# Second layer norm: order of the mean and variance steps on ScalarE and VectorE, and the split of the centring with GpSimd

A Trainium2 kernel in raw Bass, reviewed for correctness before it was run.

## The reference

~~~python
import math
import jax, jax.numpy as jnp
from jax import lax
import numpy as np
D_MODEL = 1024
BATCH = 1
SEQ = 256
DEPTH = 2
DEC_BATCH = 8
DEC_SEQ = 1
PAST_LEN = 2048
PAGE_SIZE = 128
MIX_WIDTH = D_MODEL
HG_WIDTH = 3 * D_MODEL // 8
HG_DK = 64
HG_DV = 64
HG_HEADS = HG_WIDTH // HG_DV
RET_WIDTH = 3 * D_MODEL // 8
RET_DV = 64
RET_HEADS = RET_WIDTH // RET_DV
RET_DK = RET_DV // 2
RET_QK = RET_HEADS * RET_DK
S5_WIDTH = MIX_WIDTH - HG_WIDTH - RET_WIDTH
S5_GROUP = 16
S5_GROUPS = S5_WIDTH // S5_GROUP
S5_STATE = 64
D_FF = 4 * D_MODEL
IN_WIDTH = 4 * HG_WIDTH + 2 * RET_QK + 2 * RET_WIDTH + S5_WIDTH
CHUNK = 16
ROPE_BASE = 10000.0
EPS = 1e-5
ALPHA = (2.0 * DEPTH) ** 0.25
BETA = (8.0 * DEPTH) ** -0.25
kernel_name = "hymba_hgrn2_retnet_s5_deepnorm_step"
def _layer_norm(x, w, b):
    xf = x.astype(jnp.float32)
    mu = jnp.mean(xf, -1, keepdims=True)
    var = jnp.mean(jnp.square(xf - mu), -1, keepdims=True)
    return ((xf - mu) * lax.rsqrt(var + EPS) * w + b).astype(x.dtype)
def _rotary(x, pos):
    half = x.shape[-1] // 2
    inv = ROPE_BASE ** (-jnp.arange(half, dtype=jnp.float32) / half)
    ang = pos[:, None] * inv[None, :]
    cos = jnp.cos(ang)[:, None, :]
    sin = jnp.sin(ang)[:, None, :]
    x1, x2 = x[..., :half], x[..., half:]
    return jnp.concatenate([x1 * cos - x2 * sin, x1 * sin + x2 * cos], axis=-1)
def _chunked_gated_linear(q, k, v, log_f, s0):
    bsz, t, h, _ = q.shape
    dv = v.shape[-1]
    q, k, v, log_f = [a.astype(jnp.float32) for a in (q, k, v, log_f)]
    pad = (-t) % CHUNK
    if pad:
        cfg = ((0, 0), (0, pad), (0, 0), (0, 0))
        q, k, v, log_f = [jnp.pad(a, cfg) for a in (q, k, v, log_f)]
    n = (t + pad) // CHUNK
    def chunks(a):
        return a.reshape(bsz, n, CHUNK, h, a.shape[-1])
    q, k, v, log_f = chunks(q), chunks(k), chunks(v), chunks(log_f)
    b = jnp.cumsum(log_f, axis=2)
    causal = jnp.tril(jnp.ones((CHUNK, CHUNK), dtype=bool))[None, None, :, :, None, None]
    diff = b[:, :, :, None] - b[:, :, None, :]
    rel = jnp.where(causal, jnp.exp(jnp.where(causal, diff, 0.0)), 0.0)
    scores = jnp.einsum('bntshk,bnthk,bnshk->bnhts', rel, q, k)
    o_intra = jnp.einsum('bnhts,bnshv->bnthv', scores, v)
    q_dec = q * jnp.exp(b)
    k_dec = k * jnp.exp(b[:, :, -1:] - b)
    chunk_decay = jnp.exp(b[:, :, -1])
    def step(state, inp):
        qd, kd, vc, cd = inp
        o = jnp.einsum('bthk,bhkv->bthv', qd, state)
        state = cd[..., None] * state + jnp.einsum('bshk,bshv->bhkv', kd, vc)
        return state, o
    xs = tuple(jnp.moveaxis(a, 1, 0) for a in (q_dec, k_dec, v, chunk_decay))
    s_final, o_inter = lax.scan(step, s0.astype(jnp.float32), xs)
    o = o_intra + jnp.moveaxis(o_inter, 0, 1)
    o = o.reshape(bsz, n * CHUNK, h, dv)[:, :t]
    return o, s_final.astype(s0.dtype)
def _s5_combine(e1, e2):
    a1r, a1i, b1r, b1i = e1
    a2r, a2i, b2r, b2i = e2
    return (a2r * a1r - a2i * a1i,
            a2r * a1i + a2i * a1r,
            a2r * b1r - a2i * b1i + b2r,
            a2r * b1i + a2i * b1r + b2i)
def _s5_scan(u, log_dt, a_re, a_im, b_re, b_im, c_re, c_im, d, x0_re, x0_im):
    bsz, t, _ = u.shape
    f32 = jnp.float32
    uf = u.astype(f32).reshape(bsz, t, S5_GROUPS, S5_GROUP)
    a_re, a_im = a_re.astype(f32), a_im.astype(f32)
    dt = jnp.exp(log_dt.astype(f32))[:, None]
    mag = jnp.exp(dt * a_re)
    ab_re = mag * jnp.cos(dt * a_im)
    ab_im = mag * jnp.sin(dt * a_im)
    den = a_re * a_re + a_im * a_im
    nr = ab_re - 1.0
    g_re = (nr * a_re + ab_im * a_im) / den
    g_im = (ab_im * a_re - nr * a_im) / den
    b_re, b_im = b_re.astype(f32), b_im.astype(f32)
    bb_re = g_re[..., None] * b_re - g_im[..., None] * b_im
    bb_im = g_re[..., None] * b_im + g_im[..., None] * b_re
    bu_re = jnp.einsum('btgc,gnc->btgn', uf, bb_re)
    bu_im = jnp.einsum('btgc,gnc->btgn', uf, bb_im)
    x0r, x0i = x0_re.astype(f32), x0_im.astype(f32)
    bu_re = bu_re.at[:, 0].add(ab_re * x0r - ab_im * x0i)
    bu_im = bu_im.at[:, 0].add(ab_re * x0i + ab_im * x0r)
    ar = jnp.broadcast_to(ab_re, bu_re.shape)
    ai = jnp.broadcast_to(ab_im, bu_re.shape)
    _, _, xr, xi = lax.associative_scan(_s5_combine, (ar, ai, bu_re, bu_im), axis=1)
    y = (jnp.einsum('gcn,btgn->btgc', c_re.astype(f32), xr)
         - jnp.einsum('gcn,btgn->btgc', c_im.astype(f32), xi))
    y = y.reshape(bsz, t, S5_WIDTH) + d * uf.reshape(bsz, t, S5_WIDTH)
    return y, xr[:, -1].astype(x0_re.dtype), xi[:, -1].astype(x0_im.dtype)
def _layer(x, pos, s_hg, s_rt, s_re, s_im, w_in, lb, hg_norm_w, ret_norm_w,
           s5_log_dt, s5_a_re, s5_a_im, s5_b_re, s5_b_im, s5_c_re, s5_c_im, s5_d,
           s5_glu_w, s5_glu_b, w_out, ln1_w, ln1_b, w_up, w_down, ln2_w, ln2_b):
    f32 = jnp.float32
    bsz, t, _ = x.shape
    proj = jnp.einsum('btd,de->bte', x, w_in)
    sizes = [HG_WIDTH] * 4 + [RET_QK] * 2 + [RET_WIDTH] * 2 + [S5_WIDTH]
    cuts = [int(c) for c in np.cumsum(sizes)[:-1]]
    hq, hf, hi, hg, rq, rk, rv, rg, su = jnp.split(proj, cuts, axis=-1)
    def heads(a, nh):
        return a.reshape(bsz, t, nh, -1)
    lbf = lb.astype(f32)
    zf = hf.astype(f32)
    f_gate = lbf + (1.0 - lbf) * jax.nn.sigmoid(zf)
    log_f = jnp.log(f_gate)
    k_hg = (1.0 - lbf) * jax.nn.sigmoid(-zf)
    o_hg, s_hg_new = _chunked_gated_linear(heads(jax.nn.silu(hq), HG_HEADS), heads(k_hg, HG_HEADS),
                                           heads(hi, HG_HEADS), heads(log_f, HG_HEADS), s_hg)
    o_hg = o_hg * lax.rsqrt(jnp.mean(jnp.square(o_hg), -1, keepdims=True) + EPS)
    o_hg = o_hg * hg_norm_w * jax.nn.silu(heads(hg, HG_HEADS).astype(f32))
    o_hg = o_hg.reshape(bsz, t, HG_WIDTH)
    q_r = _rotary(heads(rq, RET_HEADS).astype(f32), pos)
    k_r = _rotary(heads(rk, RET_HEADS).astype(f32), pos) * (RET_DK ** -0.5)
    log_gamma = jnp.log1p(-jnp.exp2(-5.0 - jnp.arange(RET_HEADS, dtype=f32)))
    log_f_r = jnp.broadcast_to(log_gamma[:, None], (bsz, t, RET_HEADS, RET_DK))
    o_rt, s_rt_new = _chunked_gated_linear(q_r, k_r, heads(rv, RET_HEADS), log_f_r, s_rt)
    mu = jnp.mean(o_rt, -1, keepdims=True)
    var = jnp.mean(jnp.square(o_rt - mu), -1, keepdims=True)
    o_rt = (o_rt - mu) * lax.rsqrt(var + EPS) * ret_norm_w.reshape(RET_HEADS, RET_DV)
    o_rt = o_rt * jax.nn.silu(heads(rg, RET_HEADS).astype(f32))
    o_rt = o_rt.reshape(bsz, t, RET_WIDTH)
    y5, s_re_new, s_im_new = _s5_scan(su, s5_log_dt, s5_a_re, s5_a_im, s5_b_re, s5_b_im,
                                      s5_c_re, s5_c_im, s5_d, s_re, s_im)
    y5 = jax.nn.gelu(y5)
    y5 = y5 * jax.nn.sigmoid(y5 @ s5_glu_w + s5_glu_b)
    mixed = jnp.concatenate([o_hg, o_rt, y5], axis=-1).astype(x.dtype) @ w_out
    x = _layer_norm(ALPHA * x + mixed, ln1_w, ln1_b)
    ff = jnp.square(jax.nn.relu(x @ w_up)) @ w_down
    x = _layer_norm(ALPHA * x + ff, ln2_w, ln2_b)
    return x, s_hg_new, s_rt_new, s_re_new, s_im_new
def setup_inputs(seed: int = 0) -> dict:
    key = jax.random.key(seed)
    ks = jax.random.split(key, 32)
    f32 = jnp.float32
    def nrm(k, shape, scale):
        return scale * jax.random.normal(k, shape, f32)
    n_idx = jnp.arange(S5_STATE, dtype=f32)
    return {
        "x_prompt": nrm(ks[0], (BATCH, SEQ, D_MODEL), 1.0),
        "x_sample": nrm(ks[1], (DEC_BATCH, DEC_SEQ, D_MODEL), 1.0),
        "state_hgrn": nrm(ks[2], (DEPTH, DEC_BATCH, HG_HEADS, HG_DK, HG_DV), 0.3),
        "state_ret": nrm(ks[3], (DEPTH, DEC_BATCH, RET_HEADS, RET_DK, RET_DV), 1.0),
        "state_s5_re": nrm(ks[4], (DEPTH, DEC_BATCH, S5_GROUPS, S5_STATE), 0.3),
        "state_s5_im": nrm(ks[5], (DEPTH, DEC_BATCH, S5_GROUPS, S5_STATE), 0.3),
        "w_in": nrm(ks[6], (DEPTH, D_MODEL, IN_WIDTH), D_MODEL ** -0.5),
        "hgrn_lb_logits": nrm(ks[7], (DEPTH, HG_WIDTH), 0.1),
        "hgrn_norm_w": 1.0 + nrm(ks[8], (DEPTH, HG_DV), 0.02),
        "ret_norm_w": 1.0 + nrm(ks[9], (DEPTH, RET_WIDTH), 0.02),
        "s5_log_dt": jax.random.uniform(ks[10], (DEPTH, S5_GROUPS), f32, math.log(1e-3), math.log(1e-1)),
        "s5_a_re": -0.5 + nrm(ks[11], (DEPTH, S5_GROUPS, S5_STATE), 0.01),
        "s5_a_im": math.pi * n_idx + nrm(ks[12], (DEPTH, S5_GROUPS, S5_STATE), 0.01),
        "s5_b_re": nrm(ks[13], (DEPTH, S5_GROUPS, S5_STATE, S5_GROUP), (2 * S5_GROUP) ** -0.5),
        "s5_b_im": nrm(ks[14], (DEPTH, S5_GROUPS, S5_STATE, S5_GROUP), (2 * S5_GROUP) ** -0.5),
        "s5_c_re": nrm(ks[15], (DEPTH, S5_GROUPS, S5_GROUP, S5_STATE), (2 * S5_STATE) ** -0.5),
        "s5_c_im": nrm(ks[16], (DEPTH, S5_GROUPS, S5_GROUP, S5_STATE), (2 * S5_STATE) ** -0.5),
        "s5_d": nrm(ks[17], (DEPTH, S5_WIDTH), 0.5),
        "s5_glu_w": nrm(ks[18], (DEPTH, S5_WIDTH, S5_WIDTH), S5_WIDTH ** -0.5),
        "s5_glu_b": nrm(ks[19], (DEPTH, S5_WIDTH), 0.01),
        "w_out": nrm(ks[20], (DEPTH, MIX_WIDTH, D_MODEL), BETA * MIX_WIDTH ** -0.5),
        "ln1_w": 1.0 + nrm(ks[21], (DEPTH, D_MODEL), 0.02),
        "ln1_b": nrm(ks[22], (DEPTH, D_MODEL), 0.02),
        "w_up": nrm(ks[23], (DEPTH, D_MODEL, D_FF), D_MODEL ** -0.5),
        "w_down": nrm(ks[24], (DEPTH, D_FF, D_MODEL), BETA * D_FF ** -0.5),
        "ln2_w": 1.0 + nrm(ks[25], (DEPTH, D_MODEL), 0.02),
        "ln2_b": nrm(ks[26], (DEPTH, D_MODEL), 0.02),
    }
def reference(x_prompt, x_sample, state_hgrn, state_ret, state_s5_re, state_s5_im,
              w_in, hgrn_lb_logits, hgrn_norm_w, ret_norm_w, s5_log_dt, s5_a_re, s5_a_im,
              s5_b_re, s5_b_im, s5_c_re, s5_c_im, s5_d, s5_glu_w, s5_glu_b, w_out,
              ln1_w, ln1_b, w_up, w_down, ln2_w, ln2_b):
    f32 = jnp.float32
    lb_prob = jax.nn.softmax(hgrn_lb_logits.astype(f32), axis=0)
    lower_bounds = jnp.cumsum(lb_prob, axis=0) - lb_prob[0:1]
    bp, tp, _ = x_prompt.shape
    pos_p = jnp.arange(tp, dtype=f32)
    pos_s = PAST_LEN + jnp.arange(x_sample.shape[1], dtype=f32)
    zero_hg = jnp.zeros((bp, HG_HEADS, HG_DK, HG_DV), f32)
    zero_rt = jnp.zeros((bp, RET_HEADS, RET_DK, RET_DV), f32)
    zero_s5 = jnp.zeros((bp, S5_GROUPS, S5_STATE), f32)
    yp, ys = x_prompt, x_sample
    hg_p, rt_p, re_p, im_p = [], [], [], []
    hg_s, rt_s, re_s, im_s = [], [], [], []
    for l in range(DEPTH):
        params = (w_in[l], lower_bounds[l], hgrn_norm_w[l], ret_norm_w[l], s5_log_dt[l],
                  s5_a_re[l], s5_a_im[l], s5_b_re[l], s5_b_im[l], s5_c_re[l], s5_c_im[l],
                  s5_d[l], s5_glu_w[l], s5_glu_b[l], w_out[l], ln1_w[l], ln1_b[l],
                  w_up[l], w_down[l], ln2_w[l], ln2_b[l])
        yp, a, b, c, d = _layer(yp, pos_p, zero_hg, zero_rt, zero_s5, zero_s5, *params)
        ys, e, f, g, h = _layer(ys, pos_s, state_hgrn[l], state_ret[l], state_s5_re[l],
                                state_s5_im[l], *params)
        hg_p.append(a); rt_p.append(b); re_p.append(c); im_p.append(d)
        hg_s.append(e); rt_s.append(f); re_s.append(g); im_s.append(h)
    new_hgrn_prompt = jnp.stack(hg_p)
    new_ret_prompt = jnp.stack(rt_p)
    new_s5_re_prompt = jnp.stack(re_p)
    new_s5_im_prompt = jnp.stack(im_p)
    new_hgrn_sample = jnp.stack(hg_s)
    new_ret_sample = jnp.stack(rt_s)
    new_s5_re_sample = jnp.stack(re_s)
    new_s5_im_sample = jnp.stack(im_s)
    return (yp, ys, new_hgrn_prompt, new_ret_prompt, new_s5_re_prompt, new_s5_im_prompt,
            new_hgrn_sample, new_ret_sample, new_s5_re_sample, new_s5_im_sample)
_drawn_inputs = setup_inputs
def setup_inputs(seed=0):
    import zlib
    import numpy as np
    out = dict(_drawn_inputs(seed))
    spreads = {}
    factors = {'hgrn_norm_w': 8.0,
     'ret_norm_w': 8.0,
     's5_a_re': 4.826,
     's5_c_re': 3.554,
     's5_c_im': 3.551,
     's5_glu_w': 7.285,
     's5_glu_b': 8.0}
    for name, (base, spread) in spreads.items():
        noise = np.random.default_rng([zlib.crc32(name.encode()), seed]).standard_normal(out[name].shape)
        drawn = base * np.exp(spread * noise) if base else spread * noise
        out[name] = __import__('jax').numpy.asarray(drawn.astype(out[name].dtype))
    for name, factor in factors.items():
        out[name] = (out[name] * factor).astype(out[name].dtype)
    return out
~~~

## The kernel before

This version passed the check below.

Parts that the change does not touch are left out, as marked.

~~~python
from contextlib import ExitStack
import numpy as np
import concourse.bass as bass
from concourse import mybir
ALU = mybir.AluOpType
ACT = mybir.ActivationFunctionType
F32 = mybir.dt.float32
F32R = mybir.dt.float32r
U8 = mybir.dt.uint8
DEPTH = 2
D_MODEL = 1024
SEQ = 256
NSAMP = 8
PAST_LEN = 2048
T = SEQ + NSAMP
KT = D_MODEL // 128
HEADS = 6
DV = 64
HG_FT = HEADS * DV // 128
RET_DK = 32
S5_TILES = 8
FF_TILES = 32
EPS = 1e-5
ALPHA = (2.0 * DEPTH) ** 0.25
LEVELS = 8
S5_STEP = 4
S5_CHUNKS = SEQ // S5_STEP
ROPE_BASE = 10000.0
GELU_C0 = 2.0 * (2.0 / np.pi) ** 0.5
GELU_C1 = GELU_C0 * 0.044715
SU, HF, HQ, HI, RQ, RK, RV, HGT, RG = 0, 2, 5, 8, 11, 13, 15, 18, 21
N_IN = 24
OUT0 = N_IN
UP_A = OUT0 + KT
DOWN_A = UP_A + FF_TILES // 2
UP_B = DOWN_A + 2 * KT
DOWN_B = UP_B + FF_TILES // 2
N_CHUNKS = DOWN_B + 2 * KT
FF_HALF = FF_TILES // 2
CHUNK = 8 * 128
RAW_SLOTS = 3
SPLIT_SLOTS = 3
AHEAD = 2
STREAM_BANKS = 3
# ... lines 45 to 52 left out
N_TILES = tile_index(N_CHUNKS - 1) + 1
PV = {}
# ... lines 55 to 59 left out
N_PV = _at
CV = {}
# ... lines 62 to 66 left out
N_CV = _at
MATS = 512 + 512 + 512 + 512
PLAN = [{c: [] for c in range(N_CHUNKS)} for _ in range(DEPTH)]
# ... lines 70 to 73 left out
LATER = (2, 0)
FIRST_LEVEL = (9, 8)
TABLES_AT = DOWN_B
TABLE_PIECES = [UP_A + 4, UP_A + 8] + [DOWN_A + _c for _c in (2, 4, 5, 6, 8, 9, 10, 12, 13, 14)] + [UP_B + _c for _c in range(1, 15)]
WIDE = T + 2
PIECES = (2, 3, 3, 2, 2, 2, 2, 2, 2)
TABLE_STEPS = len(PIECES)
FIRST_UNITS = 10
ROT_AT = 4
# ... lines 83 to 85 left out
    _plan(S5_FROM[_l], ("s5_sel",), layers=(_l,))
    _plan(S5_FROM[_l] + 1, ("s5_in", 0), layers=(_l,))
    _plan(S5_FROM[_l] + 2, ("s5_in", 1), layers=(_l,))
    _plan((14, 5)[_l], ("s5_in_sample",), layers=(_l,))
for _l in range(DEPTH):
    _s = LATER[_l]
    _plan(FIRST_LEVEL[_l] - 1, ("hg_first", 0), ("hg_first", 1), layers=(_l,))
    _plan(FIRST_LEVEL[_l], ("hg_first", 2), layers=(_l,))
    for _r in range(1, 7):
        _plan(8 + _s + _r, *[("hg_level", _r, _h) for _h in range(2)], layers=(_l,))
    _plan(11, ("tr_hi", 0), ("tr_hi", 1), ("tr_hi_sample",), ("tr_hk_sample",), layers=(_l,))
    _plan((14, 5)[_l], ("s5_out", 0), layers=(_l,))
    _plan((15, 6)[_l], ("s5_out", 1), layers=(_l,))
    _plan((15, 7)[_l], ("s5_out_sample",), layers=(_l,))
    for _f in range(3):
        _plan(13 + _s + _f, ("hg_kv", _f), layers=(_l,))
    _plan((18, 10)[_l], ("glu", 0), ("glu", 1), layers=(_l,))
    _plan(15 + _s, ("hg_far", 0), ("hg_far", 1), layers=(_l,))
    _plan(16, ("tr_rk", 0), ("tr_rk", 1), ("ret_score", 0), ("ret_score", 1), layers=(_l,))
    _plan(16 + _s, ("tr_hkd", 0), ("tr_hkd", 1), layers=(_l,))
    _plan(17, ("ret_score", 2), ("ret_score", 3), layers=(_l,))
    _plan(18, ("tr_rv_sample",), ("tr_rk_sample",), ("tr_rv", 0), ("tr_rv", 1), ("ret_score", 4), ("ret_score", 5), layers=(_l,))
    _plan(17 + _s, ("hg_o_sample",), ("hg_o", 0), ("hg_o", 1), ("hg_o", 2), ("hg_state",), layers=(_l,))
    _plan(19 + _s, ("hg_ms",), layers=(_l,))
    if _l:
        _plan(21, ("hg_rs", 0), ("hg_rs", 1), ("hg_rs", 2), layers=(_l,))
_plan(20, ("ret_kv", 0), ("ret_kv", 1), ("ret_o", 0), ("ret_o", 1), ("ret_o", 2), ("ret_state",))
_plan(21, ("ret_o_sample",))
_plan(22, ("ret_mu", 0), ("ret_mu", 1), ("ret_mu", 2))
_plan(22, ("hg_rs", 0), ("hg_rs", 1), ("hg_rs", 2), layers=(0,))
_plan(OUT0, ("ret_var",), ("ret_rs", 0), ("ret_rs", 1), ("ret_rs", 2))
_plan(DOWN_B + 5, ("ln2_shift", 0), ("ln2_shift", 1))
SUMMED = KT - 2
_plan(DOWN_B + 13, ("ln2_mu", "sum"))
_plan(N_CHUNKS - 1, ("ln2_mu", KT - 2), ("ln2_sq", "sum"), ("ln2_sq", KT - 2), ("ln2_mu", KT - 1), ("ln2_sq", KT - 1))
_plan(OUT0 + 2, ("ln1_shift", 0))
_plan(OUT0 + 3, ("ln1_shift", 1))
_plan(OUT0 + 6, ("ln1_sq", 0), ("ln1_sq", 1), ("ln1_mu", 2), ("ln1_sq", 2))
_plan(OUT0 + 7, ("ln1_mu", 3), ("ln1_sq", 3))
BEHIND_SEVEN = 4
_plan(UP_A, *[(_n, _k) for _k in range(4, KT) for _n in ("ln1_mu", "ln1_sq")])
for _l in range(DEPTH - 1):
    _plan(TABLES_AT, *[("s5_tab_in", _l + 1, _t) for _t in range(4)], layers=(_l,))
    _plan(TABLES_AT + 1, *[("s5_tab_near", _l + 1, _h) for _h in range(2)], layers=(_l,))
UNITS_OF = {"s5_out": lambda u: [],
            **{_n + "_shift": lambda u: [u[:1]] if u[1] == 0 else [] for _n in ("ln1", "ln2")},
            "ln1_mu": lambda u: [u[:1]] if u[1] == 2 else [],
            "ln1_sq": lambda u: [u[:1]] if u[1] == 0 else [],
            **{"ln2_" + _n: lambda u: [u[:1]] if u[1] == "sum" else [] for _n in ("mu", "sq")},
            "hg_first": lambda u: [("hg_level", 0, h) for h in range(2)] if u[1] == 0 else []}
UNIT_ORDER = [(_l, u) for _l in range(DEPTH) for c in range(N_CHUNKS) for u in PLAN[_l][c] for u in UNITS_OF.get(u[0], lambda u: [u])(u)]
UNIT_AT = {u: n for n, u in enumerate(UNIT_ORDER)}
BY_ROW_TILE = ("hg_level", "hg_far", "ret_score")
UNITS_DONE = {}
for _at in UNIT_ORDER:
    if _at[1][0] not in BY_ROW_TILE:
        UNITS_DONE[_at] = len(UNITS_DONE) + 1
MIX_BANKS = 4
UNSPLIT = ((0, 1, 2, 3, 4, 5, 6, 7, 8, 9, 10, 11, 12, 13, 14, 15, 16, 17, 18, 19, 20, 21, 23, 24, 25), (12, 13, 14, 15, 16, 17, 18, 19, 20, 21, 22, 23, 24, 25))
SPLIT = [_n % N_CHUNKS not in UNSPLIT[_n // N_CHUNKS] for _n in range(DEPTH * N_CHUNKS)]
FIRST_SPLIT = [min(_c for _c in range(N_CHUNKS) if _c not in UNSPLIT[_l]) for _l in range(DEPTH)]
BY_POOL = 3
BLOCK = 32
PACKED_LEVELS = 5
def build(nc, xT, weights, vectors, matrices, constants, level_masks, state_hg, state_rt, state_s5,
          y_out, hg_p_out, rt_p_out, s5_p_out, hg_s_out, rt_s_out, s5_s_out):
    with ExitStack() as ctx:
        def sb(name, shape, dt=F32):
            return ctx.enter_context(nc.sbuf_tensor(name, shape, dt))
        def sem(name):
            return ctx.enter_context(nc.semaphore(name))
        w_raw = sb("w_raw", [128, RAW_SLOTS, CHUNK])
        w_high = sb("w_high", [128, SPLIT_SLOTS, CHUNK], F32R)
        w_low = sb("w_low", [128, SPLIT_SLOTS, CHUNK], F32R)
        a_high = sb("a_high", [128, KT, T], F32R)
        a_low = sb("a_low", [128, KT, T], F32R)
        X1 = sb("X1", [128, KT, T])
        MIX = sb("MIX", [128, KT, T])
        rot = sb("rot", [128, 2, S5_TILES, S5_CHUNKS])
        mag_step = sb("mag_step", [128, S5_TILES, S5_CHUNKS])
        s5_near = sb("s5_near", [128, S5_TILES, 128])
        consts = sb("consts", [128, N_CV])
        masks = sb("masks", [128, PACKED_LEVELS, BLOCK], U8)
        vecs = sb("vecs", [128, DEPTH, N_PV])
        mats = sb("mats", [128, MATS])
        s5x0 = sb("s5x0", [128, DEPTH, 2, S5_TILES, NSAMP])
        Cs = sb("Cs", [128, S5_TILES, 32])
        s5xs = sb("s5xs", [128, 2, S5_TILES, NSAMP])
        s5fin = sb("s5fin", [128, 2, S5_TILES])
        par = sb("par", [128, 20, S5_TILES])
        low = sb("low", [128, 8, HG_FT])
        st_p = sb("st_p", [128, 5, DV])
        S_hg = sb("S_hg", [128, HG_FT, NSAMP, DV])
        S_rt = sb("S_rt", [128, 2, NSAMP, DV])
        near = sb("near", [128, 2, HG_FT, 2, 128])
        near_packed = sb("near_packed", [128, 2, 2 * HG_FT, BLOCK])
        V_tok = sb("V_tok", [128, 2, 2, 384])
        head_sd = sb("head_sd", [128, 2, 3, HEADS])
        with ExitStack() as residual_stream:
            X = residual_stream.enter_context(nc.sbuf_tensor("X", [128, KT, T], F32))
            with ExitStack() as mixers:
                def msb(name, shape, dt=F32):
                    return mixers.enter_context(nc.sbuf_tensor(name, shape, dt))
                scratch = msb("scratch", [128, 8448])
                Kg = msb("Kg", [128, HG_FT, T])
                Qg = msb("Qg", [128, HG_FT, T])
                Fg = msb("Fg", [128, HG_FT, SEQ])
                Fs = msb("Fs", [128, HG_FT, NSAMP])
                U = msb("U", [128, 2, T])
                QR = msb("QR", [128, 2, T])
                KR = msb("KR", [128, 2, T])
                late = msb("late", [128, 5760])
        with ExitStack() as mlp:
            def fsb(name, shape, dt=F32):
                return mlp.enter_context(nc.sbuf_tensor(name, shape, dt))
            pre_x = fsb("pre_x", [128, KT * T], F32R)
            h_high = fsb("h_high", [128, FF_HALF, T], F32R)
            h_low = fsb("h_low", [128, FF_HALF, T], F32R)
            relu = fsb("relu", [128, 2, T])
            h_full = fsb("h_full", [128, 2, T])
            pre_a = fsb("pre_a", [128, KT + 2, WIDE], F32R)
            row_sums = fsb("row_sums", [128, 2, 2])
        def flat(a, b):
# ... lines 209 to 213 left out
        V_OWN = (0, 1, 0, 1, 0, 2)
# ... lines 215 to 230 left out
        RS = flat(6144, 8448).rearrange("p (a b) -> p a b", a=HEADS)
# ... lines 232 to 235 left out
        Vf, Y = MIX[:, 0:6, :], MIX[:, 6:8, :]
        sq0 = flat(KT * T, KT * T + T)
        sq_r = flat(KT * T + T, KT * T + 2 * T)
        ln1_shift, ln1_d, ln1_rs = (late[:, 4874 + T * i:4874 + T * i + T] for i in range(3))
        pre_high = [pre_a[:, k, :] for k in range(KT)]
        pre_low = [pre_a[:, KT, :], pre_a[:, KT + 1, :]] + [pre_x[:, WIDE * i:WIDE * i + WIDE] for i in range(KT - 2)]
# ... lines 242 to 260 left out
        stream_bank = [ctx.enter_context(nc.psum_tensor(f"stream{i}", [128, 512], F32)) for i in range(STREAM_BANKS)]
        mix_bank = [ctx.enter_context(nc.psum_tensor(f"mix{i}", [128, 512], F32)) for i in range(MIX_BANKS)]
        y5_bank = ctx.enter_context(nc.psum_tensor("y5_bank", [128, 2, 256], F32))
# ... lines 264 to 324 left out
        sqsum2_ready = sem("sqsum2_ready")
        mean2_ready = sem("mean2_ready")
        mean2_copied = sem("mean2_copied")
        var2_ready = sem("var2_ready")
        deviation2_ready = sem("deviation2_ready")
# ... lines 330 to 372 left out
        MIX_ORDER = (0, 1, 2, 6, 7, 3, 4, 5)
# ... lines 374 to 422 left out
        def _(pool):
# ... lines 424 to 453 left out
            for l in range(DEPTH):
# ... lines 455 to 481 left out
                def centre():
                    pool.wait_ge(mean2_copied, l + 1)
                    for m in range(BY_POOL, KT):
                        pool.wait_ge(xc2_ready, 8 * l + m + 1)
                        pool.tensor_tensor(X[:, m, :], X[:, m, :], ln1_d, ALU.subtract).then_inc(pool_centred, 1)
                if l + 1 < DEPTH:
                    wait_unit(pool, l, ("glu", 1))
# ... lines 489 to 910 left out
        def _(act):
# ... lines 912 to 965 left out
            def mixer_work(l, c):
# ... lines 967 to 1057 left out
                if c == 18 + s:
# ... lines 1059 to 1065 left out
                    for ft in range(3):
                        b, fu = got(l, ("hg_o", ft))
                        act.activation(MIX[:, ft, 0:SEQ], b[:, 0:SEQ], ACT.Copy).then_inc(ohg_copied, 1)
                        copied(ohg_copied, 7 * l + 4 + ft + 1, fu)
                        act.activation(head_sq[:, ft, :], MIX[:, ft, :], ACT.Square).then_inc(hsq_ready, 1)
                    b, fu = got(l, ("hg_state",))
                    if l:
# ... lines 1073 to 1108 left out
                if c == 23:
                    for ft in range(3):
                        act.wait_ge(orc_ready, 3 * l + ft + 1)
                        act.activation(head_sq[:, 3 + ft, :], MIX[:, 3 + ft, :], ACT.Square).then_inc(rsq_ready, 1)
            def head_root(l, name, w, ready):
                b, fu = got(l, name)
# ... lines 1115 to 1121 left out
                act.wait_ge(chunk_done, l * N_CHUNKS + N_IN)
                for i in (0, 1, 2):
                    split_a(l, i, hmix_ready, 3 * l + i + 1)
                for i in (6, 7):
                    split_a(l, i, glu_done, l + 1)
                gate_sigmoid(l, 5)
                head_root(l, ("ret_var",), 1, rsd_ready)
                for i in range(3, 6):
                    split_a(l, i, rmix_ready, 3 * l + i - 2)
            def ln1_columns(l):
                at, _ = PV["ln1_w"]
                act.activation(pre_a[:, 0:KT, T:WIDE].rearrange("p k j -> p j k"), vecs[:, l, at:at + 2 * KT].rearrange("p (j k) -> p j k", j=2), ACT.Copy).then_inc(columns_ready, 1)
            def ln1_scaled(l, m):
                act.wait_ge(xc_ready, 8 * l + m + 1)
                act.activation(pre_high[m][:, 0:T], X1[:, m, :], ACT.Copy, scale=pv(l, "ln1_w")[:, m:m + 1]).then_inc(prehigh_ready, 1)
            def ln1_square(l, m):
                act.activation(sq[:, m, :], X1[:, m, :], ACT.Square).then_inc(xsq_ready, 1)
            def ln1_mean(l):
                b, fu = got(l, ("ln1_mu",))
                act.activation(ln1_d, b[:, 0:T], ACT.Copy).then_inc(mean_ready, 1)
                act.activation(sq0, b[:, 0:T], ACT.Square).then_inc(mean_ready, 1)
                copied(mean_ready, 2 * l + 2, fu)
            def ln1_deviation(l):
                act.wait_ge(var_ready, l + 1)
                act.activation(sq0, sq_r, ACT.Sqrt, bias=cv("eps")).then_inc(deviation_ready, 1)
            def ln1_step(l, c):
                if c == OUT0 + 4:
                    b, fu = got(l, ("ln1_shift",))
                    act.activation(ln1_shift, b[:, 0:T], ACT.Copy, scale=float(KT / 2)).then_inc(shift_ready, 1)
                    copied(shift_ready, l + 1, fu)
                    ln1_columns(l)
                for at, tiles in ((OUT0 + 5, (0, 1, 2)), (OUT0 + 6, (3, 4)), (OUT0 + 7, (5, 6)), (OUT0 + 7, (7,))):
                    if c == at:
                        for m in tiles:
                            ln1_scaled(l, m)
                        for m in tiles:
                            ln1_square(l, m)
                if c == UP_A:
                    ln1_mean(l)
            def ln1_output(l, m):
                act.wait_ge(xn_ready, 8 * l + m + 1)
                act.activation(X1[:, m, :], X1[:, m, :], ACT.Identity, bias=pv(l, "ln1_b")[:, m:m + 1]).then_inc(x1_ready, 1)
                act.wait_ge(x1_ready, 8 * l + m + 1)
                act.activation(a_high[:, m, :], X1[:, m, :], ACT.Copy).then_inc(ahigh_ready, 1)
            def ln2_square(l, m):
                act.wait_ge(xc2_ready, 8 * l + m + 1)
                act.activation(X1[:, m, :], X[:, m, :], ACT.Square).then_inc(xsq2_ready, 1)
            def ln2_step(l, c):
                k = c - DOWN_B
                if k == 6:
                    b, fu = got(l, ("ln2_shift",))
                    act.activation(ln1_shift, b[:, 0:T], ACT.Copy, scale=float(KT / 2)).then_inc(shift2_ready, 1)
                    copied(shift2_ready, l + 1, fu)
                if k == 8:
                    for m in range(3):
                        ln2_square(l, m)
                elif k > 8 and k % 2:
                    ln2_square(l, (k - 3) // 2)
            def norm(l):
                ln2_square(l, KT - 1)
                b, fu = got(l, ("ln2_mu",))
                act.activation(ln1_d, b[:, 0:T], ACT.Copy).then_inc(mean2_copied, 1)
                copied(mean2_copied, l + 1, fu)
                act.activation(sq0, ln1_d, ACT.Square).then_inc(mean2_ready, 1)
                act.wait_ge(var2_ready, l + 1)
                act.activation(sq0, sq_r, ACT.Sqrt, bias=cv("eps")).then_inc(deviation2_ready, 1)
                for m in range(KT):
                    act.wait_ge(scaled2_ready, 8 * l + m + 1)
                    to, done = (a_high, ahigh_ready) if l + 1 < DEPTH else (X, y_ready)
                    act.activation(to[:, m, :], X[:, m, :], ACT.Identity, bias=pv(l, "ln2_b")[:, m:m + 1]).then_inc(done, 1)
            def ln2_output(l, m):
                act.wait_ge(a_ready, 24 * (l + 1) + m + 1)
                act.activation(X[:, m, :], X[:, m, :], ACT.Identity, bias=pv(l, "ln2_b")[:, m:m + 1]).then_inc(x2_ready, 1)
            def linear_sums(l, m):
                act.wait_ge(chunk_done, l * N_CHUNKS + UP_A + m + 1)
                g = l * N_TILES + tile_index(UP_A + m)
                act.activation(row_sums[:, m % 2, :], stream_bank[g % STREAM_BANKS][:, T:WIDE], ACT.Copy).then_inc(sums_ready, 1)
            def linear_hidden(l, m):
                n = 16 * l + m
                act.wait_ge(linear_ready, n + 1)
                act.activation(relu[:, m % 2, :], relu[:, m % 2, :], ACT.Relu, scale=-1.0, bias=row_sums[:, m % 2, 1:2]).then_inc(linear_relu, 1)
                if m >= 2:
                    act.wait_ge(h_ready, 32 * l + m - 1)
                act.wait_ge(linear_relu, n + 1)
                act.activation(h_full[:, m % 2, :], relu[:, m % 2, :], ACT.Square).then_inc(linear_full, 1)
                act.wait_ge(linear_full, n + 1)
                act.activation(h_high[:, m, :], h_full[:, m % 2, :], ACT.Copy).then_inc(hhigh_ready, 1)
            def hidden(l, m):
                c = UP_B + m - FF_HALF
                p, fr = tile(l, c)
                n = FF_HALF * l + m - FF_HALF
                if m >= FF_HALF + 2 or l:
                    act.wait_ge(hfull_ready, n - 1)
                act.activation(relu[:, m % 2, :], p, ACT.Relu).then_inc(relu_ready, 1)
                copied(relu_ready, n + 1, fr)
                act.wait_ge(hfull_ready, n + 1)
                act.activation(h_high[:, m % FF_HALF, :], h_full[:, m % 2, :], ACT.Copy).then_inc(hhigh_ready, 1)
            for m in range(0, KT, 2):
                act.dma_start(X[:, m:m + 2, :], xT[:, m:m + 2, :]).then_inc(x_loaded[m // 2], 16)
            act.wait_ge(vecs_loaded, 16)
            s5_dt(0)
            act.wait_ge(dve_step, 3)
            act.activation(low[:, 0:2, :], low[:, 2:4, :], ACT.Exp).then_inc(softmax_exp, 1)
            s5_sin(0)
            split_high(0)
            for m in range(KT):
                if m % 2 == 0:
                    act.wait_ge(x_loaded[m // 2], 16)
                act.activation(a_high[:, m, :], X[:, m, :], ACT.Copy).then_inc(ahigh_ready, 1)
            split_high(1)
            for l in range(DEPTH):
                for c in range(N_CHUNKS):
                    n = l * N_CHUNKS + c
                    if split_late(n + 1):
                        split_high(n + 1)
                    if not split_late(n + AHEAD):
                        split_high(n + AHEAD)
                    if c < N_IN:
                        mixer_work(l, c)
                        if l and c in (1, 2, 3, 4):
                            ln2_output(l - 1, 2 * c - 2)
                            ln2_output(l - 1, 2 * c - 1)
                        if l == 0 and c == ROT_AT:
                            s5_rot(0)
                        if c == N_IN - 1:
# ... lines 1247 to 1278 left out
        def _(dve):
            last = {"sem": None, "n": 0}
            count = {}
            def put(ins, s=None):
# ... lines 1283 to 1285 left out
                last["sem"], last["n"] = s, count[s.name]
            def settle():
                dve.wait_ge(last["sem"], last["n"])
            def chain(ins, s=None):
                put(ins, s)
                settle()
            def free(s):
                settle()
                dve.sem_inc(s, 1)
            def got(l, name):
# ... lines 1296 to 1311 left out
            def s5_tables(l):
# ... lines 1313 to 1361 left out
                of_turn = far_turn.unsqueeze(1).broadcast_to([128, 2, n])
                settle()
                chain(tt(far_turn.rearrange("p (j k) -> p j k", j=S5_TILES), row(TH).unsqueeze(2).broadcast_to([128, S5_TILES, S5_CHUNKS]),
                         cv("steps").unsqueeze(1).broadcast_to([128, S5_TILES, S5_CHUNKS]), ALU.mult))
# ... lines 1366 to 1380 left out
                put(cp(mag_step[:, :, :], row(T1).unsqueeze(2).broadcast_to([128, S5_TILES, S5_CHUNKS])))
                settle()
                put(dve.memset(mag_step[:, :, 0:1], 0.0))
                yield
# ... lines 1385 to 1424 left out
            def s5_half(l, h):
# ... lines 1426 to 1431 left out
                p1, p2, p3 = (p.rearrange("p (r j k) -> p r j k", r=2, j=4) for p in (P1, P2, P3))
                settle()
                put(tt(p1, bb, c, ALU.mult))
                put(tt(p2, bb, s, ALU.mult))
# ... lines 1436 to 1438 left out
                for r in range(2):
                    at = slice(256 * r, 256 * r + 256)
                    put(dve.tensor_tensor_scan(P2[:, at], mag_step[:, js, :].rearrange("p j k -> p (j k)"), P1[:, at], 0.0, ALU.mult, ALU.add))
                settle()
                put(tt(p1, p2, c, ALU.mult))
                chain(tt(p3, p2, s, ALU.mult))
# ... lines 1445 to 1455 left out
            def s5_states(l):
                settle()
                if l:
                    dve.wait_ge(outs["s5_p"], 16 * l)
# ... lines 1460 to 1499 left out
            def level_decay(l, r):
# ... lines 1501 to 1508 left out
                if r == 0:
                    dve.wait_ge(gate_ready, 9 * l + 9)
                settle()
                if r == 0:
                    put(tt(halves(kdec[0], 1)[0], k_l, F_r, ALU.mult), dec_ready)
# ... lines 1514 to 1521 left out
                G2 = Gg[:, :, :].rearrange("p f (n c) -> p (f n) c", c=2 * half)
                settle()
                chain(tt(G2[:, :, 0:half], G2[:, :, 0:half], F2[:, :, 2 * half - 1:2 * half].broadcast_to([128, nb, half]), ALU.mult))
                if r < 7:
# ... lines 1526 to 1535 left out
            def rotary(l, X_):
                sw = swapped
                settle()
                chain(dve.stream_shuffle(sw, X_[:, :, :], [i ^ 16 for i in range(32)]))
                put(tt(X_[:, :, :], X_[:, :, :], cv("cos").unsqueeze(1).broadcast_to([128, 2, T]), ALU.mult))
# ... lines 1541 to 1548 left out
            def hgrn_sample_decay(l):
                dve.wait_ge(states_loaded, 32 * (l + 1))
                S = S_hg[:, :, :, :].rearrange("p a b v -> p (a b) v")
                put(tt(S, S, Fs[:, :, :].rearrange("p a b -> p (a b)").unsqueeze(2).broadcast_to([128, 24, DV]), ALU.mult))
            def hgrn_sample_add(l, ft):
                b, fu = got(l, ("hg_kv", ft))
                S = S_hg[:, ft, :, :].rearrange("p b v -> p (b v)")
                settle()
                put(tt(S, S, b[:, :], ALU.add), shg_ready)
                free(fu)
            def hgrn_sample_q(l):
                settle()
                for ft in range(3):
                    put(tt(qs_hg[:, ft, :, :], S_hg[:, ft, :, :], Qg[:, ft, SEQ:T].unsqueeze(2).broadcast_to([128, NSAMP, DV]), ALU.mult),
                        qshg_ready if ft == 2 else None)
            def ret_sample_add(l, i):
                b, fu = got(l, ("ret_kv", i))
                n = 128 if i == 0 else 64
                S = S_rt[0:n, i, :, :].rearrange("p b v -> p (b v)")
                put(stt(S, S, cv("gamma")[0:n, i:i + 1], b[0:n, :], ALU.mult, ALU.add), srt_ready)
                free(fu)
            def ret_sample_q(l):
                settle()
                for i in range(2):
                    put(tt(qs_rt[:, i, :, :], S_rt[:, i, :, :], QR[:, i, SEQ:T].unsqueeze(2).broadcast_to([128, NSAMP, DV]), ALU.mult),
# ... lines 1574 to 1587 left out
            def head_scale(l, name, w, ready):
                settle()
                for ft in range(3):
                    b, fu = got(l, (name, ft))
                    put(tt(MIX[:, 3 * w + ft, :], MIX[:, 3 * w + ft, :], b[:, 0:T], ALU.mult), ready)
                    free(fu)
            def mixer_work(l, c):
# ... lines 1595 to 1621 left out
                if c == 15 + s:
                    for h in range(2):
                        wait_unit(dve, l, ("hg_level", 6, h))
                    settle()
                    put(tt(kdec[0], Kg[:, :, 0:256], Gg, ALU.mult), dec_ready)
                    if l:
# ... lines 1628 to 1658 left out
                if c == (23, 22)[l]:
                    settle()
                    put(tt(MIX[:, 0:3, :], MIX[:, 0:3, :], gates[:, 0:3, :], ALU.mult))
                    head_scale(l, "hg_rs", 0, hmix_ready)
            def mixer_end(l):
# ... lines 1664 to 1666 left out
                dve.wait_ge(rsq_ready, 3 * l + 3)
                settle()
                put(tt(MIX[:, 3:6, :], MIX[:, 3:6, :], gates[:, 3:6, :], ALU.mult))
                head_inverse(l, 1, rsd_ready, rrs_ready)
# ... lines 1671 to 1673 left out
            def residual(l, m):
# ... lines 1675 to 1679 left out
                else:
                    settle()
                    put(tt(X1[:, m, :], X[:, m, :], p, ALU.add), xc_ready)
                free(fr)
# ... lines 1684 to 1695 left out
            def ln1_step(l, c):
                if OUT0 < c < UP_A:
                    residual(l, c - 1 - OUT0)
                if c == OUT0 + 4:
                    dve.wait_ge(shift_ready, l + 1)
                    settle()
                    for m in range(4):
                        shift(l, m)
# ... lines 1704 to 1723 left out
                if c == UP_A:
                    b, fu = got(l, ("ln1_sq",))
                    dve.wait_ge(mean_ready, 2 * l + 2)
                    put(tt(sq_r, b[:, 0:T], sq0, ALU.subtract), var_ready)
                    free(fu)
            def linear(l, m):
                dve.wait_ge(sums_ready, 16 * l + m + 1)
                p, fr = tile(l, UP_A + m)
                put(stt(relu[:, m % 2, :], ln1_d, row_sums[:, m % 2, 0:1], p, ALU.mult, ALU.subtract))
                free(fr)
                if m == 0:
                    dve.wait_ge(deviation_ready, l + 1)
                    chain(dve.reciprocal(ln1_rs, sq0))
                put(tt(relu[:, m % 2, :], relu[:, m % 2, :], ln1_rs, ALU.mult), linear_ready)
            def ln1_scale(l, m):
                chain(tt(X1[:, m, :], X1[:, m, :], ln1_d, ALU.subtract))
                put(stt(X1[:, m, :], X1[:, m, :], pv(l, "ln1_w")[:, m:m + 1], ln1_rs, ALU.mult, ALU.mult), xn_ready)
            def residual_down(l, m):
                p, fr = tile(l, DOWN_B + 2 * m + 1)
                put(tt(X[:, m, :], X[:, m, :], p, ALU.add), raw2_ready if m < 3 else xc2_ready)
                free(fr)
            def ln2_shifted(l, m, s=None):
                put(tt(X[:, m, :], X[:, m, :], ln1_shift, ALU.subtract), s)
            def ln2_step(l, c):
                k = c - DOWN_B
                if k % 2 == 0:
                    residual_down(l, k // 2 - 1)
                if k == 7:
                    dve.wait_ge(shift2_ready, l + 1)
                    for m in range(3):
                        ln2_shifted(l, m, xc2_ready)
                    ln2_shifted(l, 3)
                    settle()
                if k == 9:
                    for m in range(4, KT):
                        ln2_shifted(l, m)
                    settle()
                if k == 8:
                    settle()
                    chain(tt(relu[:, 0, :], X[:, 2, :], X[:, 3, :], ALU.add))
                if k in (10, 12):
                    settle()
                    put(tt(relu[:, 0, :], relu[:, 0, :], X[:, k // 2 - 1, :], ALU.add), xsum2_ready if k // 2 == SUMMED else None)
                if k == 9:
                    dve.wait_ge(xsq2_ready, 8 * l + 2)
                    chain(tt(relu[:, 1, :], X1[:, 0, :], X1[:, 1, :], ALU.add))
                if k in (10, 11, 13, 15):
                    m = 2 if k == 10 else (k - 5) // 2
                    dve.wait_ge(xsq2_ready, 8 * l + m + 1)
                    chain(tt(relu[:, 1, :], relu[:, 1, :], X1[:, m, :], ALU.add), sqsum2_ready if m + 1 == SUMMED else None)
            def half_down(l, m):
                p, fr = tile(l, DOWN_A + 2 * m + 1)
                dve.wait_ge(x1_ready, 8 * l + m + 1)
                put(stt(X[:, m, :], X1[:, m, :], ALPHA, p, ALU.mult, ALU.add))
                free(fr)
            def hidden(l, m):
                n = FF_HALF * l + m - FF_HALF
                dve.wait_ge(relu_ready, n + 1)
                put(tt(h_full[:, m % 2, :], relu[:, m % 2, :], relu[:, m % 2, :], ALU.mult), hfull_ready)
            def hidden_low(l, m):
                dve.wait_ge(hhigh_ready, 32 * l + m + 1)
                put(tt(h_low[:, m % FF_HALF, :], h_full[:, m % 2, :], h_high[:, m % FF_HALF, :].bitcast(F32), ALU.subtract), h_ready)
            def norm(l):
                def centred(m):
                    put(tt(X[:, m, :], X[:, m, :], ln1_d, ALU.subtract))
                dve.wait_ge(mean2_copied, l + 1)
                centred(0)
                ms, fs = got(l, ("ln2_sq",))
                dve.wait_ge(mean2_ready, l + 1)
                put(tt(sq_r, ms[:, 0:T], sq0, ALU.subtract), var2_ready)
                free(fs)
                for m in range(1, BY_POOL):
                    centred(m)
                dve.wait_ge(deviation2_ready, l + 1)
                chain(dve.reciprocal(sq_r, sq0))
                def scaled(m):
                    if m >= BY_POOL:
                        dve.wait_ge(pool_centred, (KT - BY_POOL) * l + m - BY_POOL + 1)
                    put(stt(X[:, m, :], X[:, m, :], pv(l, "ln2_w")[:, m:m + 1], sq_r, ALU.mult, ALU.mult), scaled2_ready)
                scaled(0)
                scaled(1)
                for m in range(KT):
                    if m + 2 < KT:
                        scaled(m + 2)
                    if l + 1 < DEPTH:
                        dve.wait_ge(ahigh_ready, 24 * (l + 1) + m + 1)
                        put(stt(a_low[:, m, :], X[:, m, :], pv(l, "ln2_b")[:, m:m + 1], a_high[:, m, :].bitcast(F32), ALU.add, ALU.subtract), a_ready)
            dve.wait_ge(vecs_loaded, 16)
            lg = [pv(l, "logits") for l in range(DEPTH)]
            chain(tt(low[:, 4, :], lg[0], lg[1], ALU.max))
            chain(tt(low[:, 2, :], lg[0], low[:, 4, :], ALU.subtract))
            chain(tt(low[:, 3, :], lg[1], low[:, 4, :], ALU.subtract))
            first_table = s5_tables(0)
            def pieces(n):
                for _ in range(n):
                    next(first_table, None)
            pieces(2)
            split_low(0)
            for m in range(KT):
                split_a(0, 0, m, X, m)
            split_low(1)
            dve.wait_ge(softmax_exp, 1)
            chain(tt(low[:, 4, :], low[:, 0, :], low[:, 1, :], ALU.add))
            chain(dve.reciprocal(low[:, 4, :], low[:, 4, :]))
            chain(tt(low[:, 2, :], low[:, 0, :], low[:, 4, :], ALU.mult))
            chain(tt(low[:, 3, :], low[:, 1, :], low[:, 4, :], ALU.mult))
            chain(tt(low[:, 0, :], low[:, 2, :], low[:, 2, :], ALU.subtract))
            chain(tt(low[:, 3, :], low[:, 2, :], low[:, 3, :], ALU.add))
            chain(tt(low[:, 1, :], low[:, 3, :], low[:, 2, :], ALU.subtract))
            for l in range(DEPTH):
                chain(ts(low[:, 6 + l, :], low[:, l, :], -1.0, 1.0, ALU.mult, ALU.add), bounds_ready if l == DEPTH - 1 else None)
            for l in range(DEPTH):
                for c in range(N_CHUNKS):
                    n = l * N_CHUNKS + c
                    if split_late(n + 1):
                        split_low(n + 1)
                    if not split_late(n + AHEAD):
                        split_low(n + AHEAD)
                    if l == 0 and c < TABLE_STEPS:
                        pieces(PIECES[c])
                    if l == 0 and c == TABLE_STEPS:
                        run(first_table)
                        dve.wait_ge(const_loaded, 48)
                    if c < N_IN:
                        mixer_work(l, c)
                        if c == N_IN - 1:
                            mixer_end(l)
                    elif c <= UP_A:
                        ln1_step(l, c)
                        if c == UP_A:
                            table = s5_tables(l + 1) if l + 1 < DEPTH else iter(())
                    elif c <= DOWN_A:
                        m = c - 1 - UP_A
                        linear(l, m)
                        if m:
                            hidden_low(l, m - 1)
                        if c == DOWN_A:
                            hidden_low(l, m)
                            ln1_scale(l, 0)
                    elif c < UP_B:
                        m = (c - DOWN_A) // 2
                        if (c - DOWN_A) % 2:
# ... lines 1866 to 1939 left out
def kernel(**inputs):
# ... lines 1941 to 1957 left out
    put("hg_norm", _columns(np.tile(a["hgrn_norm_w"], (1, 2)), 1))
# ... lines 1959 to 1986 left out
    ins = [nc.dram_tensor("in_" + n, v.shape, mybir.dt.from_np(v.dtype), kind="ExternalInput").ap() for n, v in arrays.items()]
    out_shapes = {"y": (128, KT, T), "hg_p": (DEPTH, 128, 3, DV), "rt_p": (DEPTH, 128, 2, DV), "s5_p": (DEPTH, 128, 2, 8),
                  "hg_s": (DEPTH, 128, 3, NSAMP, DV), "rt_s": (DEPTH, 128, 2, NSAMP, DV), "s5_s": (DEPTH, 128, 2, 8, NSAMP)}
    out_aps = [nc.dram_tensor("out_" + n, s, F32, kind="ExternalOutput").ap() for n, s in out_shapes.items()]
# ... lines 1991 to 2004 left out
~~~

## The change

The change shortens the critical path of the second layer norm at the end of each layer. ScalarE squares the mean straight out of PSUM before it copies the mean to SBUF, so VectorE can form the variance earlier. VectorE computes the variance first and centres tile 0 while ScalarE takes the square root. It centres tile 1 only after tile 0 has been scaled and handed on, and GpSimd takes one more tile (`BY_POOL = 2`).

~~~diff
--- before.py
+++ after.py
@@ -143,9 +143,9 @@
 MIX_BANKS = 4
 UNSPLIT = ((0, 1, 2, 3, 4, 5, 6, 7, 8, 9, 10, 11, 12, 13, 14, 15, 16, 17, 18, 19, 20, 21, 23, 24, 25), (12, 13, 14, 15, 16, 17, 18, 19, 20, 21, 22, 23, 24, 25))
 SPLIT = [_n % N_CHUNKS not in UNSPLIT[_n // N_CHUNKS] for _n in range(DEPTH * N_CHUNKS)]
 FIRST_SPLIT = [min(_c for _c in range(N_CHUNKS) if _c not in UNSPLIT[_l]) for _l in range(DEPTH)]
-BY_POOL = 3
+BY_POOL = 2
 BLOCK = 32
 PACKED_LEVELS = 5
 def build(nc, xT, weights, vectors, matrices, constants, level_masks, state_hg, state_rt, state_s5,
           y_out, hg_p_out, rt_p_out, s5_p_out, hg_s_out, rt_s_out, s5_s_out):
@@ -1179,11 +1179,11 @@
                     ln2_square(l, (k - 3) // 2)
             def norm(l):
                 ln2_square(l, KT - 1)
                 b, fu = got(l, ("ln2_mu",))
+                act.activation(sq0, b[:, 0:T], ACT.Square).then_inc(mean2_ready, 1)
                 act.activation(ln1_d, b[:, 0:T], ACT.Copy).then_inc(mean2_copied, 1)
                 copied(mean2_copied, l + 1, fu)
-                act.activation(sq0, ln1_d, ACT.Square).then_inc(mean2_ready, 1)
                 act.wait_ge(var2_ready, l + 1)
                 act.activation(sq0, sq_r, ACT.Sqrt, bias=cv("eps")).then_inc(deviation2_ready, 1)
                 for m in range(KT):
                     act.wait_ge(scaled2_ready, 8 * l + m + 1)
@@ -1785,23 +1785,23 @@
                 put(tt(h_low[:, m % FF_HALF, :], h_full[:, m % 2, :], h_high[:, m % FF_HALF, :].bitcast(F32), ALU.subtract), h_ready)
             def norm(l):
                 def centred(m):
                     put(tt(X[:, m, :], X[:, m, :], ln1_d, ALU.subtract))
-                dve.wait_ge(mean2_copied, l + 1)
-                centred(0)
+                settle()
                 ms, fs = got(l, ("ln2_sq",))
                 dve.wait_ge(mean2_ready, l + 1)
                 put(tt(sq_r, ms[:, 0:T], sq0, ALU.subtract), var2_ready)
                 free(fs)
-                for m in range(1, BY_POOL):
-                    centred(m)
+                dve.wait_ge(mean2_copied, l + 1)
+                centred(0)
                 dve.wait_ge(deviation2_ready, l + 1)
                 chain(dve.reciprocal(sq_r, sq0))
                 def scaled(m):
                     if m >= BY_POOL:
                         dve.wait_ge(pool_centred, (KT - BY_POOL) * l + m - BY_POOL + 1)
                     put(stt(X[:, m, :], X[:, m, :], pv(l, "ln2_w")[:, m:m + 1], sq_r, ALU.mult, ALU.mult), scaled2_ready)
                 scaled(0)
+                centred(1)
                 scaled(1)
                 for m in range(KT):
                     if m + 2 < KT:
                         scaled(m + 2)
~~~

## The check

The check is the build for the chip, then a run in the instruction-level simulator with its race detector on. The run must end, and the outputs must be finite and agree with the reference within bounds. The ways it can end:

A. it passes
B. a data race: two accesses to the same memory (SBUF, PSUM or DRAM) that nothing orders, a PSUM bank conflict among them
C. a semaphore race: a wait that different increments can meet, or an increment or clear that is not ordered with a wait and can change what the wait sees
D. deadlock or hang: instructions wait on each other for ever, whether the build finds the cycle, the simulator stops, or the run times out
E. NaN or inf turns up in an output or on the way
F. wrong values: finite, but they differ from the reference by more than the check allows
G. a read of memory that was never written or still holds another tile's data, or an access out of bounds
H. the build refuses the kernel: no space, an operand or instruction that the hardware rules do not allow, or a check of the builder such as low-precision accumulation
I. the chip stops the program with an error

## The review, before the run

**Tiles of `X` on VectorE (highest risk).** `put` issues an instruction and records its semaphore. Only `settle`, `chain` and `free` wait for it. The new order has three steps to check.
- Tile 0: `centred(0)` is followed by `chain(dve.reciprocal(sq_r, sq0))`. That waits for the reciprocal and, since the engine finishes in order, for `centred(0)`. `scaled(0)` then reads a finished `X[:, 0, :]`.
- Tile 1: the code is `scaled(0)`, `centred(1)`, `scaled(1)`. `centred(1)` writes `X[:, 1, :]` through `put`, and `scaled(1)` reads and rewrites the same 264 columns in the very next VectorE instruction. In `scaled`, the only wait sits under `if m >= BY_POOL`, and 1 < 2, so it is skipped. There is no `settle` between the two.
- Before the change, `centred(1)` and `centred(2)` stood ahead of the reciprocal's `chain`, so that wait covered them. The move took tile 1 out from under it.

The Trainium skill's page "VectorE: DVE Perf Modes" says that the pipeline drain does not make a same-engine read after write safe, and that a semaphore is the ordering. The rest of the kernel obeys this. `ln1_scale` runs the same subtract-then-scale pair with `chain(tt(X1[:, m, :], ...))` first. `ln1_output` on ScalarE waits on its own `x1_ready` before reading `X1`. No visible line leaves such a pair open, which suggests the detector checks pairs on one engine. This place deserves the least trust.

**`a_low` reads of `X`.** These wait for `ahigh_ready`, which ScalarE raises after `scaled2_ready` for the same tile. Safe.

**GpSimd share.** `for m in range(BY_POOL, KT)` now gives 6 increments of `pool_centred` per layer. VectorE waits for `6*l + m - 1`: tile 2 of layer 0 needs 1 and tile 7 needs 6; in layer 1 they need 7 and 12. Counts match.

Tile 2 is new to GpSimd. It waits for `xc2_ready >= 8*l + 3`, which the shift at `k == 7` provides. Earlier readers of `X[:, 2, :]` are the VectorE sum and ScalarE's `ln2_square`. The sum is ordered through `xsum2_ready` and the mean matmul, the square by ScalarE's program order, and both precede `mean2_copied`. Safe.

**Mean bank in PSUM.** ScalarE now reads it twice, and `copied(mean2_copied, l + 1, fu)` frees it after the Copy. The Square is earlier on the same in-order engine, so its read is over too. The kernel already relies on such order: `hgrn_sample_q` signals `qshg_ready` only on its third write. VectorE reads the `ln2_sq` bank, which is another unit's bank.

**`sq0` and `sq_r`.** By the listed sizes they lie over `h_high`. The Square still follows `got(l, ("ln2_mu",))`, which needs the last down chunk, so the matmuls reading `h_high` are over. VectorE reads `sq0` after `mean2_ready`. ScalarE overwrites it with the root only after `var2_ready`, and the reciprocal waits for `deviation2_ready`. Safe.

**`ln1_d`.** VectorE waits for `mean2_copied` before `centred(0)`, which also covers `centred(1)`. GpSimd has its own wait. Safe.

**Semaphore counts and cycles.** `mean2_ready`, `mean2_copied`, `var2_ready` and `deviation2_ready` each rise once per layer and are awaited at `l + 1`. ScalarE issues Square and Copy without waiting for anything in VectorE's `norm`, and VectorE issues the variance before waiting for the root. No cycle.

**Numerics.** The Square now takes the fp32 mean from PSUM instead of its fp32 copy, which is the same value. Shapes and dtypes do not change. If the simulator runs each engine strictly in order, the numbers would come out right, so the exposure is the detector.

Chances: A 14%, B 79%, C 1%, D 1%, E 0.5%, F 3%, G 0.5%, H 0.5%, I 0.5%.

Forecast: B

## The result

The version failed with a data race.

~~~text
RaceCondition: Single-core race (core 0)
READ(X) without proper synchronization with prior op WRITE(X) which is DVE instruction #608, but this READ is only synchronized with DVE instructions through #606.
Prior Instruction I-10303 : DVE TensorTensor out=[dt.float32@X_set+264:[[2112, 128], [1, 264]]] in=[dt.float32@X_set+264:[[2112, 128], [1, 264]], dt.float32@late_set+5138:[[5760, 128], [1, 264]]] op=AluOpType.subtract  update:S[dve_step]++1
Current Instruction I-10304 : DVE TensorScalarPtr out=[dt.float32@X_set+264:[[2112, 128], [1, 264]]] in=[dt.float32@X_set+264:[[2112, 128], [1, 264]], dt.float32@vecs_set+49:[[134, 128], [1, 1]], dt.float32@scratch_set+2376:[[8448, 128], [1, 264]]] op0=AluOpType.mult reverse0=False op1=AluOpType.mult reverse1=False apply_transpose=False is_tensor_scalar_addr=False is_scalar_tensor_tensor=True is_tensor_tensor_scan=False negate_second_output=False  update:S[scaled2_ready]++1
~~~

## The repair

A later version passed the same check. Against the failing version:

~~~diff
--- before.py
+++ after.py
@@ -138,19 +138,19 @@
 BY_ROW_TILE = ("hg_level", "hg_far", "ret_score")
 UNITS_DONE = {}
 for _at in UNIT_ORDER:
     if _at[1][0] not in BY_ROW_TILE:
         UNITS_DONE[_at] = len(UNITS_DONE) + 1
 MIX_BANKS = 4
 UNSPLIT = ((0, 1, 2, 3, 4, 5, 6, 7, 8, 9, 10, 11, 12, 13, 14, 15, 16, 17, 18, 19, 20, 21, 23, 24, 25), (12, 13, 14, 15, 16, 17, 18, 19, 20, 21, 22, 23, 24, 25))
 SPLIT = [_n % N_CHUNKS not in UNSPLIT[_n // N_CHUNKS] for _n in range(DEPTH * N_CHUNKS)]
 FIRST_SPLIT = [min(_c for _c in range(N_CHUNKS) if _c not in UNSPLIT[_l]) for _l in range(DEPTH)]
-BY_POOL = 2
+BY_POOL = 1
 BLOCK = 32
 PACKED_LEVELS = 5
 def build(nc, xT, weights, vectors, matrices, constants, level_masks, state_hg, state_rt, state_s5,
           y_out, hg_p_out, rt_p_out, s5_p_out, hg_s_out, rt_s_out, s5_s_out):
     with ExitStack() as ctx:
         def sb(name, shape, dt=F32):
             return ctx.enter_context(nc.sbuf_tensor(name, shape, dt))
         def sem(name):
             return ctx.enter_context(nc.semaphore(name))
@@ -1794,19 +1794,18 @@
                 dve.wait_ge(mean2_copied, l + 1)
                 centred(0)
                 dve.wait_ge(deviation2_ready, l + 1)
                 chain(dve.reciprocal(sq_r, sq0))
                 def scaled(m):
                     if m >= BY_POOL:
                         dve.wait_ge(pool_centred, (KT - BY_POOL) * l + m - BY_POOL + 1)
                     put(stt(X[:, m, :], X[:, m, :], pv(l, "ln2_w")[:, m:m + 1], sq_r, ALU.mult, ALU.mult), scaled2_ready)
                 scaled(0)
-                centred(1)
                 scaled(1)
                 for m in range(KT):
                     if m + 2 < KT:
                         scaled(m + 2)
                     if l + 1 < DEPTH:
                         dve.wait_ge(ahigh_ready, 24 * (l + 1) + m + 1)
                         put(stt(a_low[:, m, :], X[:, m, :], pv(l, "ln2_b")[:, m:m + 1], a_high[:, m, :].bitcast(F32), ALU.add, ALU.subtract), a_ready)
             dve.wait_ge(vecs_loaded, 16)
             lg = [pv(l, "logits") for l in range(DEPTH)]
~~~

## Which parts matter

Each of these was run through the same check:

- only the part of the repair at lines 147 to 147 (from `BY_POOL = 2`) of the failing version: failed with a data race, as before
- only the part of the repair at lines 1803 to 1803 (from `centred(1)`) of the failing version: gave wrong values ("output 0 (1, 256, 1024): relative error 3.619e-02 (under 2e-2 is asked for); farthest at (0, 19, 131): 0.4603283107280731 for 0.8160440325737 / output 1 (8, 1, 1024): relative error 2.698e-02 (under 2e-2 is asked for); farthest at (2, 0, 236): 1.3053735494613647 for 1.1539044380187988 / output 2 (2, 1, 6, 64, 64): relative error 1.454e-02 (under 2e-2 is asked for); farthest at (1, 0, 3, 25, 23): -0.11174309253692627 for -0.05085541680455208")

## Why

**The fault.** In the failing `norm`, VectorE runs `scaled(0)`, `centred(1)`, `scaled(1)` with nothing between the last two. `centred(1)` goes out through `put`, which issues the instruction and notes its semaphore without waiting. `scaled(1)` then reads `X[:, 1, :]`. Its only wait stands under `if m >= BY_POOL`. With `BY_POOL = 2` and m = 1 that wait is skipped.

**The message.**
- `X_set+264` with 264 columns is tile 1, since a tile holds T = 264 columns.
- The subtract's second input, `late_set+5138`, is `ln1_d` (4874 + 264).
- The scale reads `scratch_set+2376`, which is `sq_r` (8·264 + 264).
- It also reads `vecs_set+49`. The row of `vecs` is 134 for two layers, so 67 each, and 49 belongs to layer 0. The detector stopped on the first layer's norm.
- The prior write is #608 and the read is ordered only through #606. Counting back in the code, `centred(1)` is #608, `scaled(0)` is #607 and the reciprocal is #606. The last wait before the pair is the one in `chain(dve.reciprocal(sq_r, sq0))`.

Before the change, `for m in range(1, BY_POOL): centred(m)` stood ahead of that `chain`. One wait on the reciprocal covered the centring of tiles 1 and 2 as well. Moving tile 1 behind the reciprocal took it out from under that wait, and no other was added.

**The repair.** It has two lines, and both are needed.
- `BY_POOL = 1` makes GpSimd's loop `range(BY_POOL, KT)` take tile 1. It also makes the `if` true for m = 1, so `scaled(1)` waits for `pool_centred` at 7·l + 1.
- Deleting `centred(1)` leaves GpSimd as the only engine that centres tile 1.

The runs of the parts decide this. With `BY_POOL = 1` alone the check still ended in a data race. VectorE's own `centred(1)` is still followed at once by `scaled(1)`, which would then wait only for GpSimd. GpSimd and VectorE would also both subtract on tile 1. Which pair the detector named in that run is not shown.

With the deletion alone no race was reported, but the values were wrong. GpSimd still began at tile 2, so nobody subtracted the mean from tile 1. The worst elements fit: features 131 and 236 of outputs 0 and 1 lie in 128 to 255, which is tile 1 if features run in blocks of 128. The input layout code is left out, so that last step is a reading.

Together the two lines cure the fault. The work moves to another engine and a real semaphore orders it before the scale. A smaller repair that keeps the VectorE split would be a `settle()` between `centred(1)` and `scaled(1)`, or `chain` in place of `put` for that tile; not run.

**What has nothing to do with it.** The repair leaves the rest of the change as it was: the Square of the mean moved ahead of the Copy on ScalarE, the earlier variance, the added `settle()`, and `centred(0)` ahead of the reciprocal. The repaired version passed with all of them. `BY_POOL` going from 3 to 2 does not open the pair by itself, since `scaled(1)` skipped its GpSimd wait at 3 as well.

**Not settled.** The numbers the failing version would have produced are not shown, since the detector stopped the run.

## On a chip

It could do harm: the Trainium skill's page "VectorE: DVE Perf Modes" reports that on trn2 a copy of the tail of a tile that the previous VectorE instruction had just written read its last columns stale when no semaphore stood between them. That copy began at the tail, whereas `scaled(1)` reads all 264 columns of tile 1 from the first, so the measurement does not carry over directly. This exact pair of instructions was not measured, so whether any columns of tile 1 would be scaled without their mean removed, and how many, is not shown.

## The review in hindsight

The review was right in letter, place and mechanism. The deciding step was to ask which wait covers each VectorE write of `X`, one tile at a time: "The move took tile 1 out from under it." It set what `put` does against what `chain` does, evaluated `if m >= BY_POOL` with 1 < 2, and found no `settle` between the two calls.

It also weighed whether a pair on one engine counts, and put it as a likelihood. It compared `ln1_scale`, which uses `chain` for the same subtract and scale, and it called on the skill's statement about the drain. The tool's #608 against #606 agrees with this.

The parts it called safe (the counts of `pool_centred`, the order on ScalarE, `sq0` and `sq_r`) were not contradicted: those lines stand in the repaired version, which passed, apart from the split value that went on to 1.

## What to carry to other kernels

When an instruction is moved past a wait in hand-synchronised code, list every read and write which that wait covered, the moved one included, and check that each is still ordered, for example by a wait or an explicit drain, before the next conflicting access to the same bytes. Two instructions in a row on VectorE need a wait or an explicit drain between a write and a read of the same bytes, since the pipeline drain that follows every VectorE instruction by itself does not order them. When work is handed to another engine, move the split constant and delete the old instruction together, and check that the next reader waits for the new engine: here one alone still raced, and the other alone left a tile uncentred.
